# A change to a kernel

A Trainium2 kernel in raw Bass for eight cores. Each change is traced through the code before it is run; then its result is given, and at the end why.

## The inputs

From the reference program:

~~~python
D_MODEL = 1024
BATCH = 8
SEQ = 2048
DEPTH = 2
MLSTM_HEADS = 4
MLSTM_HEAD_DIM = 256
MLSTM_WIDTH = MLSTM_HEADS * MLSTM_HEAD_DIM
MLSTM_CHUNK = 128
CONV_WIDTH = 4
POOL_WINDOWS = (2, 4, 8, 16)
POOL_GROUPS = 4
POOL_GROUP_DIM = 128
POOL_WIDTH = POOL_GROUPS * POOL_GROUP_DIM
N_BRANCH = 2
SPLIT_POINTS = (
    MLSTM_WIDTH,
    2 * MLSTM_WIDTH,
    3 * MLSTM_WIDTH,
    4 * MLSTM_WIDTH,
    4 * MLSTM_WIDTH + MLSTM_HEADS,
    4 * MLSTM_WIDTH + 2 * MLSTM_HEADS,
    4 * MLSTM_WIDTH + 2 * MLSTM_HEADS + POOL_WIDTH,
)
N_IN = 4 * MLSTM_WIDTH + 2 * MLSTM_HEADS + POOL_WIDTH + N_BRANCH * D_MODEL
D_FF_DENSE = 2816
N_EXPERTS = 8
TOP_K = 2
D_FF_EXPERT = 3584
N_DENSE = (DEPTH + 1) // 2
N_MOE = DEPTH // 2
EPS = 1e-6
kernel_name = "hybrid_mlstm_pool_moe_adaln"
def setup_inputs(seed: int = 0) -> dict:
    key = jax.random.key(seed)
    ks = jax.random.split(key, 32)
    f32 = jnp.float32
    D, W, H, P = D_MODEL, MLSTM_WIDTH, MLSTM_HEADS, POOL_WIDTH
    nrm = lambda kk, shape, fan_in: jax.random.normal(kk, shape, f32) * (fan_in ** -0.5)
    noise = lambda kk, shape, s: s * jax.random.normal(kk, shape, f32)
    return {
        "x": jax.random.normal(ks[0], (BATCH, SEQ, D), f32),
        "c": jax.random.normal(ks[1], (BATCH, D), f32),
        "norm_mix": 1.0 + noise(ks[2], (DEPTH, D), 0.05),
        "norm_ffn": 1.0 + noise(ks[3], (DEPTH, D), 0.05),
        "w_ada": 0.5 * nrm(ks[4], (DEPTH, D, 6 * D), D),
        "b_ada": noise(ks[5], (DEPTH, 6 * D), 0.02),
        "w_in": nrm(ks[6], (DEPTH, D, N_IN), D),
        "conv_w": nrm(ks[7], (DEPTH, CONV_WIDTH, 2 * W), CONV_WIDTH),
        "i_bias": noise(ks[8], (DEPTH, H), 0.1),
        "f_bias": jnp.linspace(3.0, 6.0, H, dtype=f32)[None, :] + noise(ks[9], (DEPTH, H), 0.1),
        "head_gain": 1.0 + noise(ks[10], (DEPTH, W), 0.05),
        "pool_w": nrm(ks[11], (DEPTH, POOL_GROUPS, POOL_GROUP_DIM, POOL_GROUP_DIM), POOL_GROUP_DIM),
        "pool_scale": 1.0 + noise(ks[12], (DEPTH, P), 0.05),
        "proj_a": nrm(ks[13], (DEPTH, W, D), W),
        "proj_b": nrm(ks[14], (DEPTH, P, D), P),
        "w_out": nrm(ks[15], (DEPTH, D, D), D),
        "ffn_w_gate": nrm(ks[16], (N_DENSE, D, D_FF_DENSE), D),
        "ffn_w_up": nrm(ks[17], (N_DENSE, D, D_FF_DENSE), D),
        "ffn_w_down": nrm(ks[18], (N_DENSE, D_FF_DENSE, D), D_FF_DENSE),
        "router_w": nrm(ks[19], (N_MOE, D, N_EXPERTS), D),
        "router_b": noise(ks[20], (N_MOE, N_EXPERTS), 0.01),
        "moe_w_gate": nrm(ks[21], (N_MOE, N_EXPERTS, D, D_FF_EXPERT), D),
        "moe_w_up": nrm(ks[22], (N_MOE, N_EXPERTS, D, D_FF_EXPERT), D),
        "moe_w_down": nrm(ks[23], (N_MOE, N_EXPERTS, D_FF_EXPERT, D), D_FF_EXPERT),
        "final_norm": 1.0 + noise(ks[24], (D,), 0.05),
    }
~~~

## The kernel

This version passes the check below. Parts that the changes do not touch are left out, as marked.

~~~python
import numpy as np
import heapq
from contextlib import ExitStack
import concourse.bacc as bacc
import concourse.bass as bass
import bass_rust
import concourse.mybir as mybir
from concourse.bass_utils import run_bass_kernel_spmd
F32 = mybir.dt.float32
BF16 = mybir.dt.bfloat16
I32 = mybir.dt.int32
U32 = mybir.dt.uint32
AF = mybir.ActivationFunctionType
ALU = mybir.AluOpType
AX = mybir.AxisListType
PE, ACT, DVE, POOL, SP = "pe", "act", "dve", "pool", "sp"
ENGS = [PE, ACT, DVE, POOL, SP]
ENGOBJ = {PE: "tensor", ACT: "scalar", DVE: "vector", POOL: "gpsimd", SP: "sync"}
GRAN = 64
ESZ = {F32: 4, BF16: 2, I32: 4, U32: 4}
LAT = {"pe": 0.22, "act": 0.13, "dve": 0.13, "pool": 0.14, "sp": 0.1}
DMA_LAT = 2.0
DMA_RATE = {True: 340e3, False: 180e3}
VBASE = 1 << 23
VROW = 1 << 24
def lat(p):
    return 0.05 if p.chan is not None else LAT[p.eng]
TABLES = {"exp": ("E", "L"), "tanh": ("E", "S"), "silu": ("S",), "ln": ("L",)}
LN_EXP = "natural_log_exp_and_others"
# ... lines 30 to 34 left out
class Prog:
    def __init__(self, nc, tag=""):
        self.nc = nc
        self.tag = tag
        self.fence = {}
        self.ops = []
        self.writer = {}
        self.readers = {}
        self.last_chan = {}
        self.shift = 0
        self.groups = []
        self.lines = {}
        self.ps = None
    def psum(self, cands, line=None):
        g = Group()
        g.line = line
        g.cands = [c if isinstance(c, tuple) else (c,) for c in cands]
        g.ops, g.banks, g.gid = [], None, len(self.groups)
        self.groups.append(g)
        return bass_rust.AP(self.ps, VBASE + g.gid * 1024, [[VROW, 128], [1, 512 * len(g.cands[0])]])
    def resolve(self, ap):
        t = getattr(ap, "tensor", None)
        if t is None or "PSum" not in type(t).__name__:
            return ap
        k = 4 // ESZ[ap.dtype]
        if ap.offset < VBASE * k:
            return ap
        part, off = divmod(ap.offset, VROW * k)
        g, r = divmod(off - VBASE * k, 1024 * k)
        dims = [list(x) for x in ap.ap]
        dims[0][0] = 4096 * k
        return bass_rust.AP(t, part * 4096 * k + r + self.groups[g].banks[0] * 512 * k, dims)
# ... lines 67 to 135 left out
        def dep(d, kind):
            p = ops[d]
            if p.eng == eng and p.chan is None and chan is None and not p.seq:
                hard = eng not in (PE, SP)
            elif p.seq and p.eng == eng:
                hard = False
            else:
                hard = True
            o.deps[d] = o.deps.get(d, False) or hard
# ... lines 145 to 175 left out
    def add_fence(self, eng, fn, ins=(), dur=0.5, rd=()):
        before = [p.idx for p in self.ops if p.eng == eng]
        o = self.add(eng, fn, [], ins, dur, rd=rd, seq=True)
        for i in before:
            o.deps.setdefault(i, False)
        self.fence[eng] = o.idx
        return o
# ... lines 183 to 195 left out
    def schedule(self, reorder=True, window=100000):
# ... lines 197 to 217 left out
        def ready(o):
            t = 0.0
            for d in o.deps:
                p = ops[d]
                f = p.fin + (lat(p) if (p.eng != o.eng or p.chan is not None or o.deps[d]) else 0.0)
                if f > t:
                    t = f
            heapq.heappush(future[o.eng], (t, o.prio, o.idx))
# ... lines 226 to 274 left out
        while done < n:
# ... lines 276 to 340 left out
            if o.chan is not None:
                s2 = max(te[e], dma_free[e == POOL])
                dma_free[e == POOL] = s2 + o.nbytes / DMA_RATE[e == POOL]
                o.fin = dma_free[e == POOL] + (DMA_LAT if e == POOL else 6.0)
            else:
                o.fin = te[e]
# ... lines 347 to 364 left out
    def _pos(self):
        for e in ENGS:
            for k, o in enumerate(self.order[e]):
                o.pos = k
    def prepare(self, stack):
# ... lines 370 to 389 left out
        esem = {e: stack.enter_context(nc.semaphore(self.tag + "s_" + e)) for e in ENGS if tot[e]}
        csem = {c: stack.enter_context(nc.semaphore(self.tag + "d_%d" % i)) for i, c in enumerate(chans)}
# ... lines 392 to 446 left out
    def wait_all(self, eng, counts):
        for c, v in counts.items():
            eng.wait_ge(self.csem[c], v)
    def emit(self, stack):
        block = stack.enter_context(self.nc.Block())
        def make(e):
            def run(eng):
                self.body(e, eng)
                if e == SP:
                    self.wait_all(eng, {c: v for c, v in self.chans.items()
                                        if self.seen[SP].get(("d", c), 0) < v})
            return run
        for e in ENGS:
            getattr(block, ENGOBJ[e])(make(e))
D, T, NP, TB, NCH = 1024, 2048, 4, 512, 4
EPS = 1e-6
DFF, DFE, NEXP = 2816, 3584, 8
NEG = -1e30
DX = D + 8
C_ID, C_MASK, C_EI, C_EB, C_MISC, C_TOK = 0, 128, 256, 264, 272, 280
NCONST = 284
# ... lines 468 to 481 left out
NBAND = 4 * (128 + 16 + 16 + 16)
NSMALL = 300
def make_band():
# ... lines 485 to 491 left out
    first = [np.where((s <= t16) & (t16 - s < win), 1.0 / np.minimum(t16 + 1, win), 0.0) - (s == t16)
             for win in (2, 4, 8, 16)]
    hi = [np.asarray(np.asarray(f, dtype=np.float32).view(np.uint32) & 0xFFFF0000, dtype=np.uint32).view(np.float32)
          for f in first]
    out += hi
    out += [f - h for f, h in zip(first, hi)]
    return np.ascontiguousarray(np.concatenate(out, axis=1), dtype=np.float32)
def build(nc, layers=(0, 1), reorder=True):
    st = ExitStack()
    P = Prog(nc)
    def dram(name, shape, kind="ExternalInput", dt=F32):
        return nc.dram_tensor(name, list(shape), dt, kind=kind).ap()
    def scratch(name, shape, dt=F32):
        return nc.dram_tensor(name, list(shape), dt).ap()
    x_d = dram("x4", [NP, 128, 4096])
    sm_d = dram("smalls", [128, NSMALL])
    fn_d = dram("fnorm", [1, D])
# ... lines 509 to 524 left out
    con_d = nc.inline_tensor(make_consts(), name="conconst").ap()
    scrM = scratch("scrM", [2, NP, 2, 4, TB])
    scrS = scratch("scrS", [2, NP, 4])
    xs1 = scratch("xs1", [NP, 128, 4096])
    xs2 = scratch("xs2", [NP, 128, 4096])
    h2s = scratch("h2s", [NP, 128, 4096], BF16)
    XRW = scratch("xrw", [T, D])
    XS = scratch("xsort", [16384, DX // 2])
    NW = 53200
    BIG = st.enter_context(nc.sbuf_tensor("BIG", [128, NW], F32))
    PS = st.enter_context(nc.psum_tensor("PS", [128, 4096], F32))
    P.ps = PS
    class Mem:
        def __init__(self, off, end):
            self.off, self.end = off, end
        def take(self, nbytes):
            o = self.off
            self.off = (o + nbytes + 63) // 64 * 64
            assert self.off <= self.end, ("sbuf", o, nbytes, self.end)
            return o
    def view(off, n, dt=F32):
        if dt == BF16:
            return BIG[:, off // 4:off // 4 + (n + 1) // 2].bitcast(BF16)[:, 0:n]
        v = BIG[:, off // 4:off // 4 + n]
        return v if dt == F32 else v.bitcast(dt)
    def new(mem, n, dt=F32):
        return view(mem.take(n * ESZ[dt]), n, dt)
    def bank(i, dt=F32):
        v = PS[:, i * 512:(i + 1) * 512]
        return v if dt == F32 else v.bitcast(dt)
    def cols(ap):
        n = 1
        for s in list(ap.shape)[1:]:
            n *= s
        return n
    def is_ps(ap):
        return "PSum" in type(ap.tensor).__name__
# ... lines 562 to 565 left out
        def fn(e):
            o_ = R(out) if dyn is None else R(out).shape_from_register(e.shape_register(dyn))
            ins = None
            for i, (l, r) in enumerate(pairs):
                r_ = r if dyn is None else r.shape_from_register(e.shape_register(dyn))
                ins = e.matmul(o_, lhsT=l, rhs=r_, start=(first and i == 0), stop=(last and i == len(pairs) - 1))
            return ins
# ... lines 573 to 576 left out
    def tr(outs, ins_, idn):
        pl = list(zip(outs, ins_))
        def fn(e):
            ins = None
            for o_, i_ in pl:
                ins = e.transpose(R(o_), i_, idn)
            return ins
        return P.add(PE, fn, list(outs), list(ins_) + [idn], (0.11 if pl[0][1].dtype == F32 else 0.056) * len(pl))
    TBL = {AF.Exp: "exp", AF.Tanh: "tanh", AF.Silu: "silu", AF.Ln: "ln"}
    R = lambda ap: P.resolve(ap)
# ... lines 587 to 591 left out
        def fn(e):
            o_, i_ = R(out), R(in_)
            if dyn is not None:
                o_ = o_.shape_from_register(e.shape_register(dyn))
                i_ = i_.shape_from_register(e.shape_register(dyn))
            kw = {} if accum is None else {"accum_out": accum}
            return e.activation(out=o_, in_=i_, func=func, bias=bias, scale=scale, **kw)
        return P.add(ACT, fn, outs, ins_, dur, tbl=TBL.get(func), rd=[dkey] if dkey else ())
    def ddur(eng, out, ins_, rate):
        n = cols(out)
        if eng == POOL:
            return 0.1 + n * (2.0e-3 if len(ins_) > 1 else 2.6e-3)
        return (80 + n / rate) / 960.0
    def tt(eng, out, a, b, op, rate=1):
        dur = 1.35 if op == ALU.pow else ddur(eng, out, [a, b], rate)
        return P.add(eng, lambda e: e.tensor_tensor(out=R(out), in0=R(a), in1=R(b), op=op), [out], [a, b], dur)
    def ts(eng, out, a, s1, op0, s2=None, op1=None, rate=1):
        ins_ = [a] + [s for s in (s1, s2) if s is not None and not isinstance(s, (int, float))]
        def fn(e):
            if op1 is None:
                return e.tensor_scalar(out=R(out), in0=R(a), scalar1=s1, scalar2=None, op0=op0)
            return e.tensor_scalar(out=R(out), in0=R(a), scalar1=s1, scalar2=s2, op0=op0, op1=op1)
        return P.add(eng, fn, [out], ins_, ddur(eng, out, [a], rate))
    def stt(out, a, s, b, op0, op1):
        ins_ = [a, b] + ([] if isinstance(s, (int, float)) else [s])
        return P.add(DVE, lambda e: e.scalar_tensor_tensor(out=R(out), in0=R(a), scalar=s, in1=R(b), op0=op0, op1=op1),
                     [out], ins_, ddur(DVE, out, ins_, 1))
    def cp(eng, out, in_, rate=1):
        if eng == ACT:
            return act(out, in_, AF.Identity)
        return P.add(eng, lambda e: e.tensor_copy(out=R(out), in_=R(in_)), [out], [in_], ddur(eng, out, [in_], rate))
    def red(out, in_, op):
        return P.add(DVE, lambda e: e.tensor_reduce(out=out, in_=in_, axis=AX.X, op=op), [out], [in_],
                     (80 + cols(in_)) / 960.0)
    def recip(out, in_):
        return P.add(DVE, lambda e: e.reciprocal(out=out, in_=in_), [out], [in_], (80 + cols(in_)) / 960.0)
    def scan(out, d0, d1, init, op0, op1):
        return P.add(DVE, lambda e: e.tensor_tensor_scan(out=out, data0=d0, data1=d1, initial=init, op0=op0, op1=op1),
                     [out], [d0, d1], (80 + 2.2 * cols(out)) / 960.0)
    def memset(eng, ap, val):
        return P.add(eng, lambda e: e.memset(ap, val), [ap], [], ddur(eng, ap, [ap], 1))
    nchan = {}
    def chan(group, n):
        i = nchan.get(group, 0)
        nchan[group] = i + 1
        return (group, i % n)
    def nbytes(ap):
        n = 1
        for s in list(ap.shape):
            n *= s
        return n * ESZ[ap.dtype]
    def dma(eng, out, in_, ch, rd=(), wr=(), cond=None, dkey=None, prio=None):
        def fn(e):
            if cond is None:
                return e.dma_start(out=out, in_=in_)
            reg, least = cond()
            def both(sem):
                with e.If_lt(reg, least):
                    e.sem_inc(sem, 16)
                with e.Else():
                    e.dma_start(out=out, in_=in_).then_inc(sem, 16)
            return both
        rd = list(rd) + ([dkey] if dkey else [])
        return P.add(eng, fn, [out], [in_], 0.55 if eng == POOL else 0.3, rd=rd, wr=wr, chan=ch,
                     nbytes=max(nbytes(out), nbytes(in_)), prio=prio)
    mem = Mem(0, NW * 4)
    CON = new(mem, NCONST)
    IDB = new(mem, 128, BF16)
    ONB = new(mem, 128, BF16)
    ident = CON[:, C_ID:C_ID + 128]
    mask = CON[:, C_MASK:C_MASK + 128]
    SML = new(mem, NSMALL)
    cuts = np.cumsum([0, 8, 16, 16, 96, 128, 8, 16, 2, 2, 8])
    CTF, NM, NF, BA, CW, PSC, HG, IB, FB, RB = [SML[:, int(a):int(b)] for a, b in zip(cuts, cuts[1:])]
    CACT = new(mem, 8, BF16)
    MOD = [new(mem, 48) for _ in range(2)]
    A1, G1H = [new(mem, 8) for _ in range(2)], [new(mem, 8) for _ in range(2)]
    A2 = [new(mem, 8) for _ in range(2)]
    HGH = [new(mem, 8) for _ in range(2)]
    NFB = new(mem, 2)
    SWA = new(mem, 768, BF16)
    UTB = SWA[:, 640:768]
    WIF, RWB = [SWA[:, 0:288], SWA[:, 288:576]], SWA[:, 576:640]
    SWBo = mem.off
    SWB = new(mem, NBAND + 1024, BF16)
    FNR = view(SWBo, 1024)
    BAND, PWB = SWB[:, 0:NBAND], [SWB[:, NBAND + i * 512:NBAND + (i + 1) * 512] for i in range(2)]
    RTS = {n: new(mem, 32) for n in ("lg", "m", "o1", "o2", "l2", "row", "s1", "s2")}
    RTI = {n: new(mem, 32, I32) for n in ("pos", "par", "half")}
    RT4 = {n: new(mem, 4) for n in ("m1", "m2", "i1", "i2", "ia", "d", "w1", "w2", "c", "ra", "rs")}
    META = new(mem, 32)
    SEL = new(mem, 32, BF16)
    CUM = new(mem, 8, BF16)
    IDXA, IDXB = new(mem, 16, I32), new(mem, 16, I32)
    FLG = new(mem, 1, I32)
    CNF = new(mem, 8)
    CNI = new(mem, 8, I32)
    SSQ, RSD, NHALF = new(mem, 8), new(mem, 8), CON[:, C_MISC:C_MISC + 4]
    MIDX = [new(mem, 24, I32) for _ in range(2)]
    MWT = [new(mem, 8) for _ in range(2)]
    MTMP = new(mem, 4)
    NRING = 5
    RING = [mem.take(8192) for _ in range(NRING)]
    XPo = mem.take(32768 + 64)
    XP = view(XPo, 4096)
    H2 = view(XPo + 16384, 4096, BF16)
    HATB = view(XPo + 24576, 1024, BF16)
    XROW = view(XPo + 26624, 1024)
    M0 = mem.off
    M1 = NW * 4
    mm_ = Mem(M0, M1)
    HP = [new(mm_, 4096, BF16) for _ in range(2)]
    NG = mm_.take(10240 + 64)
    SQ = [view(NG + 8192 + i * 1024, 512, BF16) for i in range(2)]
    RR = view(NG, 512)
    NT = [view(NG + 2048 * (1 + i), 512) for i in range(3)]
    ROW = [view(NG + 2048 * i, 512) for i in range(5)]
    GCOL = [new(mm_, 64) for _ in range(2)]
    SOLDB = [new(mm_, 4) for _ in range(2)]
    SM = new(mm_, 16)
    SMALL = new(mm_, 32)
    TAIL, CTAIL, CTMP = [new(mm_, 48) for _ in range(3)]
    MBo = mm_.off
    MB = [new(mm_, 512) for _ in range(2)]
    MCAR = new(mm_, 1)
    WHB = new(mm_, 4, BF16)
    FBASE = mm_.off
    QT = [new(mm_, 1024, BF16) for _ in range(2)]
    KT = [new(mm_, 1024, BF16) for _ in range(2)]
    QW = new(mm_, 1024, BF16)
    KTM = [new(mm_, 1024, BF16) for _ in range(2)]
    VTM = [new(mm_, 1024, BF16) for _ in range(2)]
    OG = [new(mm_, 1024, BF16) for _ in range(2)]
    VW = new(mm_, 1024, BF16)
    HATM = VW
    YC = [new(mm_, 512) for _ in range(3)]
    T5 = [new(mm_, 512) for _ in range(2)]
    SIGT = [new(mm_, 256) for _ in range(2)]
    DT = new(mm_, 1280)
    PT = new(mm_, 1280, BF16)
    WIB = new(mm_, 512)
    TMo = mm_.take(2048)
    TMPD = view(TMo, 512)
    JUNK = view(TMo, 256, BF16)
    CST = new(mm_, 4 * 520)
    CBF = new(mm_, 4 * 520, BF16)
    UTM = [new(mm_, 512, BF16) for _ in range(5)]
    PLD = [new(mm_, 512, BF16) for _ in range(2)]
    SG = [new(mm_, 512) for _ in range(2)]
    HAT = new(mm_, 4096, BF16)
    MG = new(mm_, 4096, BF16)
    HBT = new(mm_, 2048, BF16)
    M2 = new(mm_, 512, BF16)
    HROW = [view(XPo + 30720, DX, BF16), view(NG + 8192, DX, BF16)]
    cst4 = CST.rearrange("p (h k f) -> p h k f", h=4, k=2)
    cbf4 = CBF.rearrange("p (h k f) -> p h k f", h=4, k=2)
    t4 = lambda a, h: a.rearrange("p (q j t) -> p q j t", q=2, j=8)[:, :, 2 * h:2 * h + 2, :]
    k3 = lambda a, k: a.rearrange("p (k t) -> p k t", k=k)
    nring = [0]
    def wload(src, n=4096, after=()):
        s = nring[0] % len(RING)
        nring[0] += 1
        v = view(RING[s], n, BF16)
        o = dma(POOL, v, src, ("w", s))
        for x in after:
            o.deps.setdefault(x.idx, True)
        return v
    def pbank(dt=F32, cands=range(8)):
        v = P.psum(cands)
        return v if dt == F32 else v.bitcast(dt)
    def run(g):
        for _ in g:
            pass
    def weave(*items):
        live = [[0, n, g] for g, n in items]
        while live:
            x = min(live, key=lambda y: y[0] / y[1])
            try:
                next(x[2])
                x[0] += 1
            except StopIteration:
                live.remove(x)
    def chain(*gens):
        for g in gens:
            if g is not None:
                yield from g
# ... lines 778 to 785 left out
    def ada(l, blks):
        for b in blks:
            pt = pbank()
            wv = k3(wload(wada_d[l, b]), 8)
            for jj in range(4):
                mm(pt[:, jj:jj + 1], [(wv[:, kc, jj * 128:(jj + 1) * 128], CACT[:, kc:kc + 1]) for kc in range(8)])
            tt(DVE, MOD[l][:, 4 * b:4 * b + 4], pt[:, 0:4], BA[:, l * 48 + 4 * b:l * 48 + 4 * b + 4], ALU.add)
            yield
    def derive1(l):
        ts(DVE, A1[l], MOD[l][:, 8:16], 1.0, ALU.add, 32.0, ALU.mult)
        tt(DVE, A1[l], A1[l], NM[:, l * 8:l * 8 + 8], ALU.mult)
        ts(DVE, HGH[l], HG[:, l * 8:l * 8 + 8], 0.5, ALU.mult)
    def derive_g1(l):
        ts(DVE, G1H[l], MOD[l][:, 16:24], 0.5, ALU.mult)
    def derive_a2(l):
        ts(DVE, A2[l], MOD[l][:, 32:40], 1.0, ALU.add, 32.0, ALU.mult)
        tt(DVE, A2[l], A2[l], NF[:, l * 8:l * 8 + 8], ALU.mult)
# ... lines 803 to 867 left out
    WJ = [512, 384, 256, 128]
    DOFF = [0, 512, 896, 1152]
    def proj_head(l, p, h):
# ... lines 871 to 873 left out
        for j4 in range(4):
# ... lines 875 to 883 left out
            for i in range(3):
                stt(y[:, 3 - i:TB], pt[:, 0:TB - 3 + i], tap(i), y[:, 3 - i:TB], ALU.mult, ALU.add)
            if p + 1 < NP:
                cp(DVE, TAIL[:, j * 3:j * 3 + 3], pt[:, TB - 3:TB])
            t5 = T5[j4 % 2]
            act(t5, y, AF.Tanh, scale=0.5)
            stt(k3((QT, KT)[qk][b], 2)[:, fc, :], t5, 1.0, y, ALU.add, ALU.mult)
            yield
        if p + 1 < NP:
            tl, ct, cm_ = t4(TAIL, h), t4(CTAIL, h), t4(CTMP, h)
            cw4 = CW[:, l * 64:l * 64 + 64].rearrange("p (q j t) -> p q j t", q=2, j=8)[:, :, 2 * h:2 * h + 2, :]
            for q in range(2):
                tq, cq, mq, wq_ = [v[:, q] for v in (tl, ct, cm_, cw4)]
                tt(POOL, cq, tq, wq_[:, :, 0:1].to_broadcast([128, 2, 3]), ALU.mult)
                tt(POOL, mq[:, :, 0:2], tq[:, :, 1:3], wq_[:, :, 1:2].to_broadcast([128, 2, 2]), ALU.mult)
                tt(POOL, mq[:, :, 2:3], tq[:, :, 2:3], wq_[:, :, 2:3], ALU.mult)
                tt(POOL, cq[:, :, 0:2], cq[:, :, 0:2], mq[:, :, 0:2], ALU.add)
                tt(POOL, cq[:, :, 0:1], cq[:, :, 0:1], mq[:, :, 2:3], ALU.add)
        wv = k3(wload(wvo_d[l, h]), 8)
        kt = k3(KT[b], 2)
# ... lines 904 to 914 left out
    def chunk_head(l, p, h):
# ... lines 916 to 929 left out
        if p > 0:
            dma(SP, WIB, scrM[l, p, 1, h:h + 1, :].partition_broadcast(128), ("wib", 0), rd=[("wi", l, p)])
            tt(POOL, k3(QW, 2), qt, WIB.unsqueeze(1).to_broadcast([128, 2, TB]), ALU.mult)
        SB = [pbank() for _ in range(3)]
        SR = [SB[0], SB[1], SB[2], SB[2][:, 256:384]]
# ... lines 935 to 955 left out
        NB = [pbank() for _ in range(3)]
# ... lines 957 to 967 left out
        if p == 0:
            cp(DVE, cst4[:, h, :, 0:256], k3(px, 2))
            cp(DVE, cst4[:, h, :, 256:257], pn[:, 0:2].unsqueeze(2))
        elif p < NP - 1:
            so = SOLDB[p % 2][:, h:h + 1]
            stt(cst4[:, h, :, 0:256], cst4[:, h, :, 0:256], so, k3(px, 2), ALU.mult, ALU.add)
            stt(cst4[:, h, :, 256:257], cst4[:, h, :, 256:257], so, pn[:, 0:2].unsqueeze(2), ALU.mult, ALU.add)
        if p < NP - 1:
            cp(DVE, cbf4[:, h, :, 0:257], cst4[:, h, :, 0:257], rate=2)
        dd, u, ssq, scl = [SMALL[:, i * 4:i * 4 + 4] for i in range(4)]
# ... lines 978 to 981 left out
        stt(u, u, EPS, ssq, ALU.mult, ALU.add)
        tt(POOL, scl, u, NHALF, ALU.pow)
        for c in range(NCH):
            stt(hatm[:, c, :], nd(c), scl[:, c:c + 1], og[:, c, :], ALU.mult, ALU.mult)
# ... lines 986 to 991 left out
    def hat_tile(p, k):
        return k3(HATB, 2)[:, k, :] if k < 2 and p % 2 else k3(HAT, 8)[:, k, :]
# ... lines 994 to 1051 left out
    def xsrc(l, p):
        return (x_d, []) if l == 0 else (xs2, [("x2", p, k) for k in range(8)])
    def load_x(l, p):
        src, key = xsrc(l, p)
        dma(SP, XP, src[p], ("xp", 0), rd=key)
    def w_out(l, p):
        mg, xp = k3(MG, 8), k3(XP, 8)
        load_x(l, p)
        for grp in range(2):
            wv = k3(wload(wo_d[l, grp]), 8)
            for d_ in range(4):
                dc = grp * 4 + d_
                pt = pbank()
                mm(pt, [(wv[:, kc, d_ * 128:(d_ + 1) * 128], mg[:, kc, :]) for kc in range(8)])
                stt(xp[:, dc, :], pt, G1H[l][:, dc:dc + 1], xp[:, dc, :], ALU.mult, ALU.add)
                yield
        if l == 0:
            dma(SP, xs1[p], XP, ("xst", 0), wr=[("x1", p)])
    def norm2(l, p):
        return norm(k3(XP, 8), A2[l], MOD[l][:, 24:32], k3(H2, 8), sq=SQL if l and p == NP - 1 else SQ)
    def norm1(l, p, behind=None):
        return norm(k3(XP, 8), A1[l], MOD[l][:, 0:8], k3(HP[p % 2], 8), behind)
    def mixer(l, post, aside):
        run(proj_head(l, 0, 0))
        if l == 0:
            dma(POOL, SWB, swb_d, ("swb", 0))
        for p in range(NP):
            for h in range(4):
                chunk_head(l, p, h)
                work = []
                if p + 1 < NP and h == (2 if p else 1):
                    load_x(l, p + 1)
                    work.append((chain(norm1(l, p + 1), gates(l, p + 1)), 18))
                if h < 3:
                    work.append((proj_head(l, p, h + 1), 9))
                elif p + 1 < NP:
                    work.append((proj_head(l, p + 1, 0), 9))
                if h == 0:
                    if p > 1:
                        work.append((norm2(l, p - 2), 8))
                    if p:
                        work.append((merge_a(l, p - 1), 16))
                elif h == 1:
                    if p > 1:
                        work.append((post(p - 2), 12))
                    if p:
                        work.append((merge_b(l, p - 1), 8))
                elif h == 2:
                    work.append((pool_branch(l, p), 8))
                elif p:
                    work.append((w_out(l, p - 1), 8))
                a = aside.get((p, h))
                if a is not None:
                    work.append((a, 2))
                weave(*work)
        weave((norm2(l, NP - 2), 8), (merge_a(l, NP - 1), 16))
        weave((post(NP - 2), 12), (merge_b(l, NP - 1), 8))
        run(w_out(l, NP - 1))
        run(norm2(l, NP - 1))
        run(post(NP - 1))
    fm = Mem(M0, M1)
    SGF = [new(fm, 1024)]
    XR = [new(fm, DX, BF16) for _ in range(3)]
    XGo = fm.off
    XG = [new(fm, 1024) for _ in range(3)]
    OT = new(fm, 1024)
    HSo = fm.take(16384)
    HS = view(HSo, 8192, BF16).rearrange("p (q k t) -> p q k t", q=2, k=8)
    Ao = fm.take(57344)
    AFF = [view(Ao + f * 2048, 1024, BF16) for f in range(28)]
    MORE = [fm.take(8192) for _ in range(3)]
    YT = [view(XPo + i * 4096, 1024) for i in range(8)]
    dmem = Mem(FBASE, M1)
    DHS0 = dmem.take(16384)
    DAFF = [new(dmem, 1024, BF16) for _ in range(22)]
    DSG = [new(dmem, 1024) for _ in range(2)]
    DHS1 = dmem.take(16384)
    DHS = [view(o, 8192, BF16).rearrange("p (q k t) -> p q k t", q=2, k=8) for o in (DHS0, DHS1)]
    DXS = [new(dmem, 1024) for _ in range(2)] + [XROW]
    DXS = [DXS + [view(o + i * 4096, 1024) for i in range(4)] for o in (XPo, DHS0)]
    ZT = view(MBo, DX // 2)
    def clear_sorted(i, behind):
        if i == 0:
            memset(POOL, ZT, 0.0)
        o_ = XS[i * 512:(i + 1) * 512, :].rearrange("(j p) d -> p j d", p=128)
        o = dma(ACT, o_, ZT.unsqueeze(1).to_broadcast([128, 4, DX // 2]), ("z", i), wr=[("z", i)])
        o.deps.setdefault(behind.idx, True)
    PAIRS = [(0, 1), (2, 3), (4, 5)]
    def ppair():
        return P.psum(PAIRS, "pair").rearrange("p (q t) -> p q t", q=2)
    LAST = []
    def gate_up(blk_src, nblk, hs, aff, sgs, dyn=None, after=()):
        for i in range(nblk):
            wv = wload(blk_src(i), after=after if i > 2 else ()).rearrange("p (g k f) -> p g k f", g=2, k=8)
            for f2 in range(2):
                f = i * 2 + f2
                fs = slice(f2 * 128, (f2 + 1) * 128)
                pg, pu = ppair(), ppair()
                for g, pt in ((0, pg), (1, pu)):
                    for q in range(2):
                        last_mm = mm(pt[:, q, :], [(wv[:, g, kc, fs], hs[:, q, kc, :]) for kc in range(8)],
                                     **(dyn["pe"] if dyn else {}))
                sg = k3(sgs[f % len(sgs)], 2)
                act(sg, pg, AF.Silu, **(dyn["act"] if dyn else {}))
                LAST[:] = [last_mm, tt(DVE, k3(aff[f], 2), sg, pu, ALU.mult)]
            yield i
    def down_dc(wv, nf, aff, dyn=None, split=True):
        pt = ppair()
        for q in range(2):
            cut = nf - 4 if (split and q == 0) else nf
            a3 = [k3(aff[f], 2) for f in range(nf)]
            LAST[0] = mm(pt[:, q, :], [(wv[:, f, :], a3[f][:, q, :]) for f in range(cut)], True, cut == nf,
                         **(dyn["pe"] if dyn else {}))
            if cut < nf:
                LAST[0] = mm(pt[:, q, :], [(wv[:, f, :], a3[f][:, q, :]) for f in range(cut, nf)], False, True,
                   **(dyn["pe"] if dyn else {}))
        return pt
    def dense(l):
        mods = chain(ada(0, [10, 11]), ada(1, [0, 1, 2, 3]))
        zero = iter(range(16))
        done = []
        for hf in range(2):
            hs = DHS[hf]
            for q in range(2):
                o = dma(SP, hs[:, q, :, :], h2s[2 * hf + q].rearrange("p (k t) -> p k t", k=8), ("dh", q),
                        rd=[("h2", 2 * hf + q)])
                if hf:
                    o.deps.setdefault(done[6].idx, True)
            done = []
            for i in gate_up(lambda i: dgu_d[i], 11, hs, DAFF, DSG):
# ... lines 1182 to 1209 left out
    LATE = Mem(FBASE, FBASE + 58 * 1024)
    XROWS = [[XROW[:, i * 512:(i + 1) * 512] for i in range(2)]] * 2 + [[new(LATE, 512) for _ in range(8)]]
    XROWS.append([new(LATE, 512) for _ in range(8)])
    HALL = LATE.take(8 * 2112)
    SQL = SQ + [new(LATE, 512, BF16) for _ in range(6)]
    HROWS = [[HROW]] * 2 + [[[view(HALL + (t * 2 + n) * 2112, DX, BF16) for n in range(2)] for t in range(4)]] * 2
    def route(l, p):
        hp, xp = k3(H2, 8), k3(XP, 8)
        Q = {k: r3(v) for k, v in RTS.items()}
        I = {k: r3(v) for k, v in RTI.items()}
        F = RT4
        if p == NP - 2:
            yield from x_rows(p)
        rw = RWB.rearrange("p (k n) -> p k n", k=8)
# ... lines 1224 to 1228 left out
        else:
            m4 = view(HALL, 8 * 528).rearrange("p (t n d) -> p t n d", t=4, n=2)[:, :, :, 512:516]
        pl = pbank()
        for t in range(4):
            mm(pl[:, t * 8:(t + 1) * 8], [(hp[:, kc, t * 128:(t + 1) * 128], rw[:, kc, :]) for kc in range(8)])
        tt(DVE, Q["lg"], r3(pl[:, 0:32]), RB.unsqueeze(1).to_broadcast([128, 4, 8]), ALU.add)
        def first_max(src, m, i, o):
            red(m, src, ALU.max)
            tt(DVE, Q["m"], src, b3(m), ALU.is_ge)
            tt(DVE, Q["m"], Q["m"], ei, ALU.mult)
            red(i, Q["m"], ALU.min)
            tt(DVE, o, ei, b3(i), ALU.is_equal)
# ... lines 1241 to 1284 left out
        ready = cp(DVE, m4[:, :, 1, 2], m4[:, :, 0, 1])
        if p == NP - 1:
            counts(found)
            ROUTED.append(ready)
        def rows(t):
            px = pbank(BF16)
            tr([px[:, kc * 128:(kc + 1) * 128] for kc in range(8)],
               [hp[:, kc, t * 128:(t + 1) * 128] for kc in range(8)], IDB)
            hrows = HROWS[p][t % len(HROWS[p])]
            cp(ACT if p == NP - 1 else (ACT, DVE)[t % 2], hrows[0][:, 0:1024], px)
        def again(t):
            hrows = HROWS[p][t % len(HROWS[p])]
            if p == NP - 1:
                ROUTED.append(cp(ACT, hrows[1][:, 0:1024], hrows[0][:, 0:1024]))
            else:
                cp(DVE, hrows[1][:, 0:1024], hrows[0][:, 0:1024], rate=4)
        def scatter(t, n):
            k = p * 4 + t
            ia = (IDXA, IDXB)[n][:, k:k + 1].bitcast(U32)
            hr = HROWS[p][t % len(HROWS[p])][n].bitcast(F32)
            if p < 2:
                cp(DVE, hr[:, 512:516], m4[:, t, n, :])
            def fn(e):
                return e.indirect_dma_start(out=XS, out_offset=bass.IndirectOffsetOnAxis(ap=ia, axis=0),
                                            in_=hr, in_offset=None, bounds_check=REG["pool"]["bc"], oob_is_err=False)
            P.add(POOL, fn, [], [ia, hr], 1.1, rd=[("reg", "pool")] + [("z", i) for i in range(16)],
                  wr=[("xs", k, "ab"[n])], chan=("sc" + "ab"[n], t % (2 if p < 2 else 4)), nbytes=262144)
        if p < NP - 1:
            for t in range(4):
                rows(t)
# ... lines 1315 to 1318 left out
        else:
# ... lines 1320 to 1325 left out
            for t in range(4):
                scatter(t, 1)
        if p != NP - 2:
            yield from x_rows(p)
    ROUTED = []
    def x_rows(p):
        xp = k3(XP, 8)
        for t in range(4):
            k = p * 4 + t
            for hf in range(2):
# ... lines 1336 to 1338 left out
                n = (t * 2 + hf) % len(XROWS[p])
                xr = XROWS[p][n]
                cp((ACT, DVE)[hf] if p < NP - 1 else DVE, xr, px)
                dma(SP, XRW[k * 128:(k + 1) * 128, hf * 512:(hf + 1) * 512], xr, ("xrs", n), wr=[("xr", k, hf)])
                yield
    REG = {}
    def pool_reg():
        def fn(e):
            REG["pool"] = {n: e.alloc_register("pool_" + n) for n in ("bc", "bt", "over")}
            e.reg_mov(REG["pool"]["bt"], T - 1)
            return e.reg_mov(REG["pool"]["bc"], 16383)
        P.add(POOL, fn, [], [], 0.1, wr=[("reg", "pool")], seq=True)
    def counts(behind):
        pq = pbank()
        mm(pq[:, 0:8], [(ONB, CUM)]).deps.setdefault(behind.idx, True)
        ts(DVE, CNF, pq[:, 0:8], 2048.0, ALU.min, 1.0, ALU.add)
        wi = RTI["pos"][:, 0:8]
        F4 = RT4["d"][:, 0:1]
        cp(DVE, wi, CNF)
        ts(DVE, wi, wi, 1, ALU.arith_shift_right)
        ts(DVE, CNI, wi, 1.0, ALU.max, 512.0, ALU.min)
        red(F4, wi, ALU.max)
        ts(DVE, FLG, F4, 512.0, ALU.is_gt)
        def init(eng, key):
            def fn(e):
                REG[key] = {n: e.alloc_register("%s_%s" % (key, n)) for n in
                            ("one", "two", "s512", "w0", "w1", "w2", "w3", "w4", "w5", "w6", "w7")}
                e.reg_mov(REG[key]["one"], 1)
                e.reg_mov(REG[key]["two"], 2)
                return e.reg_mov(REG[key]["s512"], 512)
            P.add(eng, fn, [], [], 0.1, wr=[("reg", key)], seq=True)
        init(PE, "pe")
        init(ACT, "act")
        init(SP, "sp")
    def set_shapes(e_):
        q = e_ % 2
        cn = CNI[0:1, e_:e_ + 1]
        def pe(e):
            r = REG["pe"]
            one = r["one"]
            e.reg_load(r["w0"], cn)
            return e.move_shape([e.shape_register(q)], [[(one, r["w0"])] + [(one, one)] * 3])
        def ac(e):
            r = REG["act"]
            one = r["one"]
            e.reg_load(r["w0"], cn)
            return e.move_shape([e.shape_register(q)],
                                [[(one, r["w0"]), (r["s512"], r["two"]), (one, one), (one, one)]])
        P.add(PE, pe, [], [cn], 0.6, rd=[("reg", "pe")], wr=[("shp", q)], seq=True)
        P.add(ACT, ac, [], [cn], 0.6, rd=[("reg", "act")], wr=[("sha", q)], seq=True)
    def load_conds():
        def fn(e):
            r = REG["sp"]
            for i in range(2):
                e.reg_load([r["w%d" % (i * 4 + j)] for j in range(4)], CNI[0:1, i * 4:i * 4 + 4])
        P.add(SP, fn, [], [CNI[0:1, :]], 1.0, rd=[("reg", "sp")], wr=[("cond",)], seq=True)
    def take_meta(xr, idx, wt):
        m = xr.bitcast(F32)[:, 512:516]
        tmp = MTMP[:, 0:3]
        ts(DVE, tmp, m[:, 0:3], 0.0, ALU.is_equal, 1e6, ALU.mult)
        tt(DVE, tmp, tmp, m[:, 0:3], ALU.add)
        ts(DVE, idx, tmp, -1.0, ALU.add)
        cp(DVE, wt, m[:, 3:4])
    def load_rows(e_, k):
        q, j = k // 4, k % 4
        n = k % (3 if e_ else 6)
        xr = (XR + [x.bitcast(BF16)[:, 0:DX] for x in XG])[n]
        r0 = e_ * 1024 + q * 512 + j * 128
        keys = [("xs", t, n) for t in range(16) for n in ("ab" if e_ else "a")]
        if j:
            memset(DVE, xr.bitcast(F32)[:, 512:516], 0.0)
        dma(SP, xr.bitcast(F32), XS[r0:r0 + 128, :], ("xl", n), rd=keys, dkey=("cond",) if j else None,
            cond=(lambda: (REG["sp"]["w%d" % e_], 128 * j + 1)) if j else None)
        px = pbank(BF16, (6, 7))
        o = tr([px[:, kc * 128:(kc + 1) * 128] for kc in range(8)],
               [xr[:, kc * 128:(kc + 1) * 128] for kc in range(8)], IDB)
        if not e_ and k == 5:
            ROUTED.append(o)
        dst = HS[:, q, :, j * 128:(j + 1) * 128]
        src = px.rearrange("p (k t) -> p k t", k=8)
        cp(DVE if k % 2 else ACT, dst, src)
        take_meta(xr, MIDX[e_ % 2][:, k * 3:k * 3 + 3], MWT[e_ % 2][:, k:k + 1])
    def rows_dma(out, out_i, in_, in_i, ch, rd=(), wr=(), add=None):
        off = lambda i: None if i is None else bass.IndirectOffsetOnAxis(ap=i.bitcast(U32), axis=0)
        def fn(e):
            return e.indirect_dma_start(out=out, out_offset=off(out_i), in_=in_, in_offset=off(in_i),
                                        bounds_check=REG["pool"]["bt"], oob_is_err=False)
        ii = out_i if in_i is None else in_i
        P.add(POOL, fn, [out] if out_i is None else [], [ii] + ([in_] if in_i is None else []), 1.1,
              rd=list(rd) + [("reg", "pool")], wr=wr, chan=ch, nbytes=524288)
    XK = [("xr", t, hf) for t in range(16) for hf in range(2)]
    def gather_x(e_, k, xg):
        rows_dma(xg, None, XRW, MIDX[e_ % 2][:, k * 3:k * 3 + 1], ("gx", k % 4),
                 rd=XK + [("xa", d, i) for d in range(e_) for i in range(8)])
    def add_half(e_, k, g, xg, behind=None, cands=(6, 7)):
        q, j = k // 4, k % 4
        px = pbank(F32, cands)
        yv = [YT[g * 4 + d_][:, q * 512 + j * 128:q * 512 + (j + 1) * 128] for d_ in range(4)]
        a = tr([px[:, d_ * 128:(d_ + 1) * 128] for d_ in range(4)], yv, ident)
        b = stt(xg[:, g * 512:(g + 1) * 512], px, MWT[e_ % 2][:, k:k + 1], xg[:, g * 512:(g + 1) * 512], ALU.mult, ALU.add)
        if behind:
            a.deps.setdefault(behind[0].idx, False)
            b.deps.setdefault(behind[1].idx, False)
    def scale_rows(k, xg, out):
        ss, rs = SSQ[:, k:k + 1], RSD[:, k:k + 1]
        act(OT, xg, AF.Square, accum=ss)
        ts(DVE, ss, ss, 1.0 / 1024.0, ALU.mult, EPS, ALU.add)
        tt(POOL, rs, ss, NHALF[:, 0:1], ALU.pow)
        stt(out, xg, rs, FNR, ALU.mult, ALU.mult)
    TURN = (0, 1, 2, 5, 6, 7, 9, 10)
    def add_rows(e_, k, behind):
        xg = XG[k % 3]
        ix = lambda n: MIDX[e_ % 2][:, k * 3 + n:k * 3 + n + 1]
        for g in range(2):
            add_half(e_, k, g, xg, behind)
        rows_dma(XRW, ix(1), xg, None, ("sx", k % 3), wr=[("xa", e_, k)])
        scale_rows(k, xg, OT)
        rows_dma(out_d, ix(2), OT, None, ("so", 0), wr=[("o", e_, k)])
    def overflow(l):
        om = Mem(FBASE, M1)
        xr, xg = new(om, DX, BF16), new(om, 1024)
        ht = new(om, 1024, BF16)
        ws = [new(om, 4096, BF16) for _ in range(2)]
        sg = new(om, 128)
        af = new(om, 28 * 128, BF16)
        yt = new(om, 1024)
        K = {}
        ht3, af3, yt3 = k3(ht, 8), k3(af, 28), k3(yt, 8)
        nw = [0]
        def row(fn, outs, ins_, ch, nb, eng):
            P.add(eng, fn, outs, ins_, 1.0, chan=ch, nbytes=nb)
        def wl(src, n):
            v = ws[nw[0] % 2][:, 0:n]
            row(lambda e: e.dma_start(out=v, in_=src(K[POOL][0])), [v], [], ("ow", nw[0] % 2), 0, POOL)
            nw[0] += 1
            return v
        row(lambda e: e.dma_start(out=xr.bitcast(F32), in_=XS[bass.ds(K[SP][1] * 128 + 8192, 128), :]), [xr], [], ("ox", 0), 0, SP)
        tr([bank(0, BF16)[:, k * 128:(k + 1) * 128] for k in range(8)],
           [xr[:, k * 128:(k + 1) * 128] for k in range(8)], IDB)
        act(ht, bank(0, BF16), AF.Identity)
        gu_f = mgu_d.rearrange("e i p n -> (e i) p n")
# ... lines 1480 to 1494 left out
        wt, idx = MWT[0][:, 0:1], MIDX[0][:, 0:3]
        take_meta(xr, idx, wt)
        rows_dma(xg, None, XRW, idx[:, 0:1], ("ow", 2))
        for hf in range(2):
# ... lines 1499 to 1504 left out
    def overflow_fences(l):
        nonlocal P
        main = P
        P = Prog(nc, "o")
        K = overflow(l)
# ... lines 1510 to 1513 left out
        REG["og"] = [st.enter_context(nc.semaphore("o_g")), 0]
        ga = st.enter_context(nc.semaphore("o_ga"))
        rel = {e: st.enter_context(nc.semaphore("o_rel_" + e)) for e in ENGS if e != SP}
        def meet(e, eng, work=None):
            if eng == SP:
                e.wait_ge(ga, 4)
                e.sem_inc(ga, -4)
                if work:
                    work(e)
                for r in rel.values():
                    e.sem_inc(r, 1)
            else:
                e.drain().then_inc(ga, 1)
                e.wait_ge(rel[eng], 1)
                e.sem_inc(rel[eng], -1)
        swq = [c for c in sub.chans if c[0] == "ow"]
        def again(e):
            sub.wait_all(e, {c: v for c, v in sub.chans.items() if c not in swq})
            for s_ in list(sub.esem.values()) + [v for c, v in sub.csem.items() if c not in swq]:
                e.sem_clear(s_)
        def pool_again(e):
            sub.wait_all(e, {c: sub.chans[c] for c in swq})
            for c in swq:
                n = sub.csem[c].num
                e.dma_reset(range(n, n + 1))
                e.sem_clear(sub.csem[c])
        for eng in ENGS:
            def fn(e, eng=eng):
                if eng == POOL:
                    r = REG["pool"]["over"]
                else:
                    r = e.alloc_register(eng + "_over")
                e.reg_load(r, FLG[0:1, :])
                with e.If_lt(r, 1):
                    e.nop()
                with e.Else():
                    meet(e, eng, lambda e: main.wait_all(e, main.settled()))
                    with e.Fori(0, 8) as ee:
                        with e.Fori(0, 8) as kk:
                            K[eng] = (ee, ee * 8 + kk)
                            sub.body(eng, e)
                            meet(e, eng)
                            if eng == POOL:
                                pool_again(e)
                            meet(e, eng, again)
            P.add_fence(eng, fn, [FLG[0:1, :]])
    def moe(l):
        dma(SP, FNR, fn_d.partition_broadcast(128), ("fn", 0))
# ... lines 1562 to 1567 left out
        ORD = (0, 4, 1, 5, 2, 6, 3, 7)
        room = [view(HSo + i * 4096, 1024) for i in range(4)] + XG + SGF[:1]
        XL = {k: room[i] for i, k in enumerate(ORD)}
        part = [RTS["s1"][:, i:i + 1] for i in range(8)]
        def squares(b, n, g):
            x_, o_ = XL[ORD[b * 4 + n]], OT[:, g * 512:(g + 1) * 512]
            act(o_, x_[:, g * 512:(g + 1) * 512], AF.Square, accum=part[b * 4 + n] if g == 0 else SSQ[:, b * 4 + n:b * 4 + n + 1])
        RING.extend(MORE)
        for e_ in range(NEXP):
            q = e_ % 2
            dyn = {"pe": dict(dyn=q, dkey=("shp", q), w=280), "act": dict(dyn=q, dkey=("sha", q), w=560)}
            for i in gate_up(lambda i, e_=e_: mgu_d[e_, i], 14, HS, AFF, SGF, dyn, () if e_ else ROUTED):
                if e_:
                    for k, j in enumerate(TURN):
                        if i == j + 2:
                            add_rows(e_ - 1, k, LAST)
                    for k, j in enumerate(TURN):
                        if i == j:
                            gather_x(e_ - 1, k, XG[k % 3])
            if e_ < last:
                set_shapes(e_ + 1)
            else:
                for k in ORD:
                    gather_x(e_, k, XL[k])
            for dc in range(8):
                wv = wload(mdn_d[e_, dc], 3584).rearrange("p (f d) -> p f d", f=28)
                pt = down_dc(wv, 28, AFF, dyn, split=dc == 0)
                act(k3(YT[dc], 2), pt, AF.Identity, scale=MOD[l][:, 40 + dc:41 + dc], **dyn["act"])
                if e_ < last:
                    for k in ((0, 1), (2, 3), (4,), (5,), (6,), (7,), (), ())[dc]:
                        load_rows(e_ + 1, k)
                elif dc >= 4:
                    for n in range((dc - 4) * 2, (dc - 3) * 2):
                        x_ = XL[ORD[n]]
                        add_half(e_, ORD[n], 0, x_)
                        squares(n // 4, n % 4, 0)
                        tt(DVE, x_[:, 0:512], x_[:, 0:512], FNR[:, 0:512], ALU.mult)
        for b in range(2):
            four = ORD[b * 4:b * 4 + 4]
            for n, k in enumerate(four):
                add_half(last, k, 1, XL[k], cands=range(8))
                squares(b, n, 1)
            ss, rs = SSQ[:, b * 4:b * 4 + 4], RSD[:, b * 4:b * 4 + 4]
            tt(DVE, ss, ss, RTS["s1"][:, b * 4:b * 4 + 4], ALU.add)
            ts(DVE, ss, ss, 1.0 / 1024.0, ALU.mult, EPS, ALU.add)
            tt(POOL, rs, ss, NHALF, ALU.pow)
            for n, k in enumerate(four):
                rs, x_ = RSD[:, b * 4 + n:b * 4 + n + 1], XL[k]
                act(x_[:, 0:512], x_[:, 0:512], AF.Identity, scale=rs)
                stt(x_[:, 512:1024], x_[:, 512:1024], rs, FNR[:, 512:1024], ALU.mult, ALU.mult)
                rows_dma(out_d, MIDX[last % 2][:, k * 3 + 2:k * 3 + 3], XL[k], None, ("so", 1 + k % 4), wr=[("o", last, k)])
    run(ada(0, [0, 1]))
    dma(POOL, SWA, swa_d, ("swa", 0))
    run(ada(0, [2, 3]))
    derive1(0)
    run(norm1(0, 0))
    run(gates(0, 0))
    def post0(p):
        dma(SP, h2s[p], H2, ("h2st", 0), wr=[("h2", p)])
        yield
    def post1(p):
        if p == NP - 1:
            for xr in XR + XG:
                memset(POOL, xr, 0.0)
        yield from route(1, p)
    def ada_then(l, blks, more):
        yield from ada(l, blks)
        more(l)
    def aside(l, turns):
        then = {5: derive_g1, 9: derive_a2}
        return {t: ada_then(l, [b], then.get(b, lambda l: None)) for b, t in enumerate(turns, 4)}
    early = [(0, 1), (0, 2), (0, 3), (1, 0), (1, 2), (1, 3)]
    mixer(0, post0, aside(0, early))
    dense(0)
    pool_reg()
    mixer(1, post1, aside(1, [(0, 0)] + early + [(2, 2)]))
    moe(1)
    P.schedule(reorder)
    P.prepare(st)
    P.emit(st)
    build.prog = P
    return st
def kernel(x, c, norm_mix, norm_ffn, w_ada, b_ada, w_in, conv_w, i_bias, f_bias, head_gain,
           pool_w, pool_scale, proj_a, proj_b, w_out, ffn_w_gate, ffn_w_up, ffn_w_down,
           router_w, router_b, moe_w_gate, moe_w_up, moe_w_down, final_norm):
    f = lambda a: np.ascontiguousarray(np.asarray(a, dtype=np.float32))
    ca = np.ascontiguousarray
    x, c, w_in = f(x), f(c), f(w_in)
    nc = bacc.Bacc("TRN2", target_bir_lowering=False)
    st = build(nc)
    def col(v):
        v = f(v)
        return v.reshape(-1, 128).T
    def blocks(w, width=512):
        k, n = w.shape
        return ca(w.reshape(k // 128, 128, n // width, width).transpose(2, 1, 0, 3).reshape(n // width, 128, -1))
    def gu(g, u):
        d, n = g.shape
        gg = g.reshape(8, 128, n // 256, 256).transpose(2, 1, 0, 3)
        uu = u.reshape(8, 128, n // 256, 256).transpose(2, 1, 0, 3)
        return np.stack([gg, uu], axis=2).reshape(n // 256, 128, 4096)
    def dn(w):
        n, d = w.shape
        return w.reshape(n // 128, 128, 8, 128).transpose(2, 1, 0, 3).reshape(8, 128, -1)
    L2 = range(2)
    w_ada, proj_a, proj_b, w_out = f(w_ada), f(proj_a), f(proj_b), f(w_out)
    conv_w, pool_w = f(conv_w), f(pool_w)
    wqk = np.stack([np.stack([blocks(np.concatenate([w_in[l][:, h * 256:(h + 1) * 256],
                                                     w_in[l][:, 1024 + h * 256:1024 + (h + 1) * 256]], axis=1))[0]
                              for h in range(4)]) for l in L2])
    wvo = np.stack([np.stack([blocks(np.concatenate([w_in[l][:, 2048 + h * 256:2048 + (h + 1) * 256],
                                                     w_in[l][:, 3072 + h * 256:3072 + (h + 1) * 256]], axis=1))[0]
                              for h in range(4)]) for l in L2])
    mg_, mu_, md_ = f(moe_w_gate)[0], f(moe_w_up)[0], f(moe_w_down)[0]
    shared = dict(
        fnorm=ca(f(final_norm).reshape(1, D)),
        wada=np.stack([blocks(w_ada[l]) for l in L2]),
        swa=ca(np.concatenate([blocks(np.concatenate([w_in[l][:, 4096:4100], np.zeros((D, 28), np.float32),
                                             w_in[l][:, 4100:4104]], axis=1), 36)[0] for l in L2]
                              + [blocks(f(router_w)[0], 8)[0], np.triu(np.ones((128, 128), np.float32), 1)], axis=1)),
        swb=ca(np.concatenate([make_band()] + [pool_w[l].transpose(1, 0, 2).reshape(128, 512) for l in L2], axis=1)),
        wqk=wqk, wvo=wvo,
        wu=np.stack([blocks(w_in[l][:, 4104:4616])[0] for l in L2]),
# ... lines 1691 to 1708 left out
    for b in range(8):
        m = dict(shared)
        m["x4"] = ca(x[b].T.reshape(8, 128, NP, TB).transpose(2, 1, 0, 3).reshape(NP, 128, 4096))
        m["smalls"] = ca(np.concatenate([col(c[b])] + smalls, axis=1))
        in_maps.append(m)
# ... lines 1714 to 1719 left out
~~~

## The check

Each version is built for the chip and then run in the instruction-level simulator with its race detector on. The run must end, and the outputs must be finite and agree with the reference within bounds. A version can fail by a data race, a semaphore race, a deadlock, NaN or inf, wrong values, a read of memory that it has not written, or a refusal by the build. The simulator fills memory that was never written with NaN and refuses most reads of bytes that still belong to an earlier tile. The race detector takes semaphore waits and drains, with what follows from them, as order. Queue order serves between TensorE's matmuls and transposes, except in the row-tile case below; on another engine it does not order a compute instruction's write after an earlier compute instruction's read, whatever the distance. It also counts as data races, when nothing orders them, two engines on one PSUM bank and 32-partition quadrant, reads included; two matmuls from different row tiles of one tiling mode into one bank and quadrant; and two Pool instructions in which different Q7 cores both read or both write the same 16 partitions, the cores being counted from each operand's start partition. A wait on an engine's compute instruction covers its earlier compute instructions. Most reads of SBUF or PSUM bytes last written under another tensor's name are refused, padding included.

## Change 1, to the kernel above

~~~diff
--- before.py
+++ after.py
@@ -683,13 +683,12 @@
     SEL = new(mem, 32, BF16)
     CUM = new(mem, 8, BF16)
     IDXA, IDXB = new(mem, 16, I32), new(mem, 16, I32)
-    FLG = new(mem, 1, I32)
-    CNF = new(mem, 8)
-    CNI = new(mem, 8, I32)
+    CNo, FLo = mem.take(64), mem.take(64)
+    CNI, FLG = view(CNo, 8, I32), view(CNo + 32, 1, I32)
+    CNF, MTMP = view(FLo, 8), view(FLo + 32, 4)
     SSQ, RSD, NHALF = new(mem, 8), new(mem, 8), CON[:, C_MISC:C_MISC + 4]
     MIDX = [new(mem, 24, I32) for _ in range(2)]
     MWT = [new(mem, 8) for _ in range(2)]
-    MTMP = new(mem, 4)
     NRING = 5
     RING = [mem.take(8192) for _ in range(NRING)]
     XPo = mem.take(32768 + 64)
@@ -1111,15 +1110,15 @@
         run(post(NP - 1))
     fm = Mem(M0, M1)
     SGF = [new(fm, 1024)]
-    XR = [new(fm, DX, BF16) for _ in range(3)]
     XGo = fm.off
     XG = [new(fm, 1024) for _ in range(3)]
+    XR = [view(XGo + i * 2112, DX, BF16) for i in range(5)]
     OT = new(fm, 1024)
     HSo = fm.take(16384)
     HS = view(HSo, 8192, BF16).rearrange("p (q k t) -> p q k t", q=2, k=8)
     Ao = fm.take(57344)
     AFF = [view(Ao + f * 2048, 1024, BF16) for f in range(28)]
-    MORE = [fm.take(8192) for _ in range(3)]
+    MORE = [fm.take(8192) for _ in range(4)]
     YT = [view(XPo + i * 4096, 1024) for i in range(8)]
     dmem = Mem(FBASE, M1)
     DHS0 = dmem.take(16384)
@@ -1401,8 +1400,8 @@
         cp(DVE, wt, m[:, 3:4])
     def load_rows(e_, k):
         q, j = k // 4, k % 4
-        n = k % (3 if e_ else 6)
-        xr = (XR + [x.bitcast(BF16)[:, 0:DX] for x in XG])[n]
+        n = k % 5
+        xr = XR[n]
         r0 = e_ * 1024 + q * 512 + j * 128
         keys = [("xs", t, n) for t in range(16) for n in ("ab" if e_ else "a")]
         if j:
@@ -1627,7 +1626,7 @@
         yield
     def post1(p):
         if p == NP - 1:
-            for xr in XR + XG:
+            for xr in XR:
                 memset(POOL, xr, 0.0)
         yield from route(1, p)
     def ada_then(l, blks, more):
~~~

### Trace

1. The diff, hunk by hunk.
   - Constants: `FLG`, `CNF`, `CNI` and `MTMP` go from four 64-byte takes to two. `CNI` and `FLG` share `CNo` (+0, +32); `CNF` and `MTMP` share `FLo` (+0, +32).
   - `fm` layout: the three separate `XR` buffers go. Five `XR` views of 2112 bytes pitch now lie over the three `XG` buffers. `MORE` grows from 3 to 4 slots, so `RING` has 9 entries in `moe`.
   - `load_rows`: the slot is `n = k % 5` for every expert, channels `("xl", 0..4)`.
   - `post1`: the memset covers `XR` only, where it covered `XR + XG`.

2. Does the packed pair overlap? `CNI` is 8 I32, 32 bytes, and `FLG` starts at +32. `CNF` is 32 bytes, and `MTMP` is 16 bytes from +32. No byte is shared. In `counts` the DVE writes `CNI`, then `FLG`. If tracking is per 64-byte line, a reader of `CNI` depends on the later `FLG` write, on the same engine. The check says that a wait on an engine's compute instruction covers its earlier compute instructions, so the `CNI` write is covered. `MTMP` and `CNF` are touched only by DVE ops. `take_meta` writes `MTMP[:, 0:3]` before reading it. Closed.

3. Does the exact space still fit? The limit is 53200·4 = 212800.
   - `CON` 1152, `IDB` 256, `ONB` 256, `SML` 1216, `CACT` 64, `MOD` 384: 3328.
   - Eight of `A1`, `G1H`, `A2`, `HGH` 512, `NFB` 64, `SWA` 1536, `SWB` (704+1024)·2 = 3456: 8896.
   - `RTS` 1024, `RTI` 384, `RT4` 704, `META` 128, `SEL` 64, `CUM` 64, `IDXA/B` 128: 11392.
   - New pair 128, `SSQ/RSD` 128, `MIDX` 256, `MWT` 128: 12032.
   - `RING` 40960: 52992. `XPo` 32832: `M0` = 85824.
   - `fm`: `SGF` 4096 → 89920 = `XGo`; `XG` 12288 → 102208; `OT` → 106304; `HS` → 122688; AFF 57344 → 180032; four `MORE` 32768 → 212800.

   `assert self.off <= self.end` holds with equality. `mm_`, `dmem` and `LATE` all start 128 bytes lower; `mm_` and `dmem` gain room.

4. Are the `XR` views in bounds and aligned? `DX` = 1032, so 2064 bytes each. The starts are `XGo` + 0, 2112, 4224, 6336 and 8448, all multiples of 64. The last ends at 10512, below 12288. `XR[1]` crosses `XG[0]`/`XG[1]`, and `XR[3]` crosses `XG[1]`/`XG[2]`. All are views of `BIG`, so the tensor name does not change. The build has nothing to refuse here.

5. Does the fourth `MORE` slot break order? `wload` takes `nring % 9`, with channel `("w", s)`. The slot 204608..212800 overlaps old mixer memory. The write is `P.add(eng, fn, [out], ...)`, an ordinary tracked output, and every added dependency points to an earlier op (`ROUTED`, for i > 2). No cycle can arise from backward edges. The internals of `add` are partly left out, but nothing printed exempts this slot.

6. Are the aliased `XR` and `XG` ordered? In trace order `gather_x(e-1, k, XG[k%3])` and `add_rows(e-1, k)` run inside `gate_up` of expert e, the last at i = 12. `load_rows(e+1, k)` follows in the down loop. `gather_x` lists `[out]`, the `XG` scatter lists `in_` as input, and `load_rows` lists `xr.bitcast(F32)` as output and `xr` as transpose input. Overlaps are therefore declared on both sides, across a DMA's completion too. The alias costs overlap, not order.

7. Does the smaller memset leave `XG` unfinite? A gather row whose index is at least T is dropped (`oob_is_err=False`), so pad rows keep stale bytes. The unmemset parts are the 48-byte gaps and `XG[2]` beyond 10512. Absolute 89920..102208 lies in `HP[0]`/`HP[1]` (85824..102208), last filled by the mixer with finite bf16 values. `XS` rows are also bf16, plus fp32 meta. An fp32 word whose upper half is a finite bf16 is finite. Pad rows get `MWT` 0 and their scatter is dropped. This direction closes.

8. What about the other direction, fp32 bytes in `XG` read as bf16 through `XR`? The load for j > 0 is conditional: `with e.If_lt(reg, least): e.sem_inc(sem, 16)` and no transfer, with `least = 128 * j + 1`. The transpose after it is unconditional: `tr([...], [xr[:, kc * 128:(kc + 1) * 128] for kc in range(8)], IDB)`. When the load is skipped, it reads whatever the slot holds. Only `xr.bitcast(F32)[:, 512:516]` is cleared.

9. How often is it skipped? `CNI` is about half the expert's count. 2048 tokens with two choices over 8 experts average 512 rows, so w is near 256. j = 3 needs w ≥ 385, a count of about 769, so it is skipped for ordinary experts. j = 2 needs w ≥ 257, which some miss.

10. First trips.
    - Expert 0: slots 0..4 hold the memset or `XS` rows. k = 3 uses slot 3, finite zeros.
    - Expert 1, loaded in the down loop of expert 0: no gather has touched `XG` yet, so slot 3 is still zero.
    - Gate-up of expert 1: `gather_x(0, k, XG[k % 3])` for k = 0..7. `XG[1]` takes k = 1, 4, 7. k = 4 is q = 1, j = 0, so 128 rows of real fp32 x; `add_half` then adds the expert output. k = 7 is all pads when j = 3 was skipped, so `XG[1]` keeps k = 4's sums.
    - Down loop of expert 1: `load_rows(2, 3)` has n = 3 and j = 3. The load is skipped. Slot 3 covers 6336..8400, that is `XG[1]` columns 560..1023 and the first columns of `XG[2]`.

11. What does the transpose read? Each fp32 word gives two bf16 elements. The lower half is the low 16 mantissa bits, essentially arbitrary. Its exponent field is all ones in about 1 of 256 cases, which is inf or NaN. With 464 words on each of 128 partitions, about 59000 lower halves give some 230 such elements. The transpose puts them in bank 6 or 7, and `cp(DVE if k % 2 else ACT, dst, src)` copies them to `HS[:, 0, :, 384:512]`. The middle and last experts repeat this, with k = 7 in slot 2 and a skipped k = 2 or 6 in slots 2 and 1.

12. Would the previous slots do the same? They would not: for e_ ≥ 1 it used only three `XR` buffers that no gather touched, so a skipped load left zeros or older bf16 rows.

13. Do those values reach the output? The gate and up matmuls read `rhs` through `shape_from_register` with w columns. A skipped tile begins at 128·j ≥ w, so its columns are unread. Banks 6 and 7 are rewritten before the next read, and `YT` is written only from dynamic-width PSUM reads. The final numbers may be intact. The non-finite values are still inputs and results of the transpose and of the copy to `HS`.

14. Weighing. Space fits to the byte, the aliases are declared, and the small packed buffers do not collide. The remaining fault is the skipped load followed by a bf16 read of fp32 rows. Data order makes it occur on every schedule for expert 2 onward, given ordinary routing. The forecast is non-finite values on the way, first at the transposes of `load_rows(2, 3)` or a nearby skipped tile. The doubt left is that they stay in columns which no later matmul reads, so a check that looks only at outputs would pass it.

Verdict before the run: it produces NaN or inf (chance of passing: 24 in 100).

### Result

The version produced NaN or inf.

~~~text
NonfiniteError: PS has 249 nan elements, 0.189971923828125%
~~~

## Trying a fix

Steps 8 to 11 found it: 249 NaN is 0.18997% of 128·1024, one bf16 `px` in `PS`, near step 11's 230. A skipped load leaves `gather_x`'s fp32 in `XR`. The slot must be cleared between that use and `tr`; the memset in `load_rows` clears only the metadata.

~~~diff
--- before.py
+++ after.py
@@ -1406,5 +1406,5 @@
         keys = [("xs", t, n) for t in range(16) for n in ("ab" if e_ else "a")]
         if j:
-            memset(DVE, xr.bitcast(F32)[:, 512:516], 0.0)
+            memset(DVE, xr.bitcast(F32), 0.0)
         dma(SP, xr.bitcast(F32), XS[r0:r0 + 128, :], ("xl", n), rd=keys, dkey=("cond",) if j else None,
             cond=(lambda: (REG["sp"]["w%d" % e_], 128 * j + 1)) if j else None)
~~~

Every conditional load now follows a memset of all 516 fp32 words of its slot, so a skipped load leaves zeros for `tr`; at `j == 0` the load always writes the slot. The memset declares its output, so it waits for gathers and scatters on the aliased `XG`, and the load waits for it. No space is added. What remains is a chance of a second fault in the aliasing, or in the stale `XG` rows that dropped gathers leave, which look finite. Chance of passing: 86 in 100.

The patched version passed the check.

The run confirms that clearing the whole slot before a conditional load removes the non-finite values; the patched version was not run on a chip. The patch cures the fault and keeps the aliased slots and the fourth `MORE` buffer. The wide memset must wait for the slot's earlier row reads, where the narrow one touched the metadata alone. That ordering rests on the partly left-out `add`.

## Why change 1 failed

The deciding rule, that a non-finite value read from PSUM fails, comes from the message; the skipped load and the unconditional transpose come from the code. Before the change, experts from 1 on used three separate `XR` buffers that no gather wrote, and expert 0 used the `XG` buffers only before the first gather.

On a chip (not run) the code points to unharmed outputs. A skipped tile starts at or beyond the shape register's width, so its `HS` columns are not streamed, and its metadata is zeroed in both versions.

The trace in hindsight. The forecast was right. Steps 8 to 11 decided it.

Step 11 is short in "With 464 words": the transpose reads 512 words, 464 in `XG[1]` and 48 in `XG[2]`, so 65536 low halves and about 256 hits if all hold real rows. Step 11 also says "k = 7 in slot 2 and a skipped k = 2 or 6 in slots 2 and 1". With w ≥ 129, k = 1 has just loaded bf16 rows into slot 1, so k = 6 is finite; k = 7 reads fp32 bytes only if k = 2 was skipped too. The message names no tile: k = 2 or k = 3 of expert 2 is likely.

The result settles step 14's doubt: values read from PSUM, here by the copy to `HS`, are checked, not only outputs. Steps 5 and 6 rested on the partly left-out `add`; the patched version passed with both in place, and with the smaller memset of step 7.

To carry over. When a conditionally loaded bf16 buffer is moved over fp32 storage, check what an unconditional reader finds after a skipped load, even if no later matmul uses those columns: here the simulator refused the NaN in PSUM.
